# A change to a kernel

A Trainium2 kernel in raw Bass. Each change is traced through the code before it is run; then its result is given, and at the end why.

## The inputs

From the reference program:

~~~python
D_MODEL = 1024
BATCH = 1
SEQ = 1024
DEPTH = 2
SSM_HEADS = 16
SSM_HEAD_DIM = 64
SSM_INNER = SSM_HEADS * SSM_HEAD_DIM
SSM_GROUPS = 2
SSM_STATE = 128
SSM_CONV = 5
SSM_CHUNK = 128
SSM_XBC = SSM_INNER + 2 * SSM_GROUPS * SSM_STATE
POOL_WIDTH = D_MODEL
POOL_WINDOWS = (2, 4, 8, 16)
POOL_GROUP = POOL_WIDTH // len(POOL_WINDOWS)
EVEN_IN = SSM_INNER + SSM_XBC + 2 * SSM_HEADS + POOL_WIDTH
EVEN_MIX = SSM_INNER + POOL_WIDTH
ATT_HEADS = 8
ATT_HEAD_DIM = 64
ATT_BLOCK = 128
REL_BUCKETS = 32
REL_MAX_DIST = 128
FF = 2816
FF_CONV = 3
EPS = 1e-6
N_EVEN = (DEPTH + 1) // 2
N_ODD = DEPTH // 2
kernel_name = 'hybrid_ssd_pool_diffattn_encoder'
~~~

The reference program's inputs, by name, type and shape:

~~~text
x: float32 [1, 1024, 1024]
c: float32 [1, 1024]
norm_g: float32 [2, 4, 1024]
w_ada: float32 [2, 1024, 6144]
b_ada: float32 [2, 6144]
e_w_in: float32 [1, 1024, 3616]
e_conv_w: float32 [1, 5, 1536]
e_conv_b: float32 [1, 1536]
e_dt_bias: float32 [1, 2, 16]
e_a_log: float32 [1, 2, 16]
e_d_skip: float32 [1, 16]
e_ssm_norm: float32 [1, 1024]
e_pool_w: float32 [1, 4, 256, 256]
e_pool_scale: float32 [1, 1024]
e_w_out: float32 [1, 2048, 1024]
o_w_qkv: float32 [1, 1024, 3072]
o_lam_q1: float32 [1, 64]
o_lam_k1: float32 [1, 64]
o_lam_q2: float32 [1, 64]
o_lam_k2: float32 [1, 64]
o_subln: float32 [1, 128]
o_w_o: float32 [1, 1024, 1024]
rel_table: float32 [32, 8]
f_w_up: float32 [2, 1024, 5632]
f_conv_w: float32 [2, 3, 2816]
f_conv_b: float32 [2, 2816]
f_w_down: float32 [2, 2816, 1024]
~~~

## The kernel

This version passes the check below. Parts that the changes do not touch are left out, as marked.

~~~python
from contextlib import ExitStack
import numpy as np
import concourse.bass as bass
from concourse import mybir
P = 128
SEQ = 1024
D = 1024
KT = D // P
CH = SEQ // P
HALF = 512
SSM_HEADS, SSM_HEAD_DIM, SSM_GROUPS, SSM_STATE = 16, 64, 2, 128
HPG = SSM_HEADS // SSM_GROUPS
SSM_XBC = 1024 + 2 * SSM_GROUPS * SSM_STATE
POOL_WINDOWS = (2, 4, 8, 16)
ATT_HEADS, ATT_DH = 8, 64
# ... lines 16 to 25 left out
P_BADA, P_C, P_SSMN, P_PSC, P_SUBLN = 0, 96, 104, 112, 120
P_NG, P_CW = 0, 64
P_FCW, P_FCB, P_CB = 0, 66, 110
U_DT, U_U, U_XS, U_Z = 0, 1, 9, 21
U_OUTB, U_OUTA = 29, 37
# ... lines 31 to 35 left out
def build(nc, io, out):
    ctx = ExitStack()
    with ctx:
        base = (nc.sbuf_base + 31) // 32 * 32
        KB = 1024
        def at(name, kb, shape, dt=F32):
            return nc.alloc_sbuf_tensor_at(name, shape, dt, offset=base + int(kb * KB))
        def sem(name):
            return ctx.enter_context(nc.semaphore(name))
        X = at("x_res", 0, [P, KT, SEQ])
        Hh = at("h_hi", 32, [P, KT, SEQ], F32R)
        Hl = at("h_lo", 64, [P, KT, SEQ], F32R)
# ... lines 48 to 51 left out
        AR = 120
# ... lines 53 to 75 left out
        MS = AR + 82
        ident = at("ident", MS, [P, P])
        ones = at("ones", MS + 0.5, [P, P])
# ... lines 79 to 84 left out
        eps = at("eps", MS + 3.8125, [P, 8])
        lamv = at("lam_v", MS + 3.875, [P, 8])
        ada_r = [at("ada_part0", AR + 80.25, [P, 256]), at("ada_part1", MS + 4.25, [P, 256])]
        nlam = at("neg_lam", MS + 3.9375, [P, 8])
        NR = ADA_END - ADA_START
# ... lines 90 to 94 left out
        pG = ctx.enter_context(nc.psum_tensor("psum_gemm", [P, 2, 1024], F32))
        pM = ctx.enter_context(nc.psum_tensor("psum_misc", [P, 2, 1024], F32))
# ... lines 97 to 101 left out
        o_dram = scratch("o_scratch", [ATT_HEADS, P, SEQ])
# ... lines 103 to 197 left out
        def sums_pe(pe, tile, first=True, last=True):
            for c in range(CH):
                mm = pe.matmul(pM[:, 1, c:c + 1], tile[:, c * P:(c + 1) * P], ones[:, 0:1],
# ... lines 201 to 223 left out
        def shift_pe(pe, e, u, x):
            s = (u + x) % 2
            pe.wait_ge(s_lo, u + x + 1)
            for w in (w_hi, w_lo):
                for k in range(KT):
                    mm = pe.matmul(pG[:, 0, 2 * x:2 * x + 2], w[:, s, k * P:(k + 1) * P],
                                   bhl[:, e // 2 - 1, k], start=(w is w_hi and k == 0), stop=(w is w_lo and k == KT - 1),
                                   skip_group_check=True)
# ... lines 232 to 238 left out
        def unnormed_pe(pe, e, dst):
            n = e // 2 - 1
            pe.wait_ge(s_wf, 32 * (n + 1))
            def unit(k, x):
                for h in range(2):
                    c = slice(h * HALF, (h + 1) * HALF)
                    mm = pe.matmul(dst(x)[:, c], w_f[:, x, k * P:(k + 1) * P], Hf[:, k, c], start=(k == 0), stop=(k == KT - 1))
# ... lines 246 to 306 left out
        def norm(who, eng, e, src, a, b, between=None, after_first=None):
# ... lines 308 to 310 left out
            def lo(k, done):
# ... lines 312 to 788 left out
        def inproj_act(act):
# ... lines 790 to 792 left out
            def yp_evac(q):
# ... lines 794 to 798 left out
                act.activation(t[:, m, n * HALF:(n + 1) * HALF],
                               pM[:, (q % 3) // 2, (q % 3) % 2 * HALF:(q % 3) % 2 * HALF + HALF], ACT.Copy,
                               scale=par[:, 0, P_PSC + 2 * g + m:P_PSC + 2 * g + m + 1]).then_inc(s_ype, 1)
# ... lines 802 to 819 left out
            for j in range(12):
# ... lines 821 to 829 left out
                act.activation(ca[:, s], cp[:, s, 0:SEQ], ACT.Identity, bias=par[:, 2, P_CB + j:P_CB + j + 1],
                               scale=par[:, 1, P_CW + j:P_CW + j + 1]).then_inc(s_tap, 1)
                if j:
                    silu(j - 1)
            for j in range(8):
# ... lines 835 to 847 left out
                if j == 7:
                    act.wait_ge(s_cs2, 2)
                    act.activation(T2[0:32, :], pM[0:32, 0], ACT.Copy).then_inc(s_T2h, 1)
# ... lines 851 to 853 left out
        def inproj_dve(dve):
# ... lines 855 to 864 left out
            for j in range(8):
# ... lines 866 to 879 left out
                dve.scalar_tensor_tensor(pg[:, s], w[:, s, 8:8 + SEQ], 1.0 / POOL_WINDOWS[g],
                                         up[:, s, 8:8 + SEQ], ALU.mult, ALU.subtract).then_inc(s_pg, 1)
# ... lines 882 to 894 left out
            for j in range(8):
                if j == 7:
                    bias_dve(dve)
                if j == 7:
# ... lines 899 to 901 left out
                    dve.tensor_tensor(T2[32:64, :], pM[0:32, 0], T2[0:32, :].bitcast(F32), ALU.subtract).then_inc(s_T2l, 1)
# ... lines 903 to 953 left out
        s_oh, s_ol = sem("split_hi_done"), sem("split_lo_done")
        s_evb, s_accs = sem("outb_then_c11"), sem("acc_saved")
        def mods_pe(pe):
            pe.wait_ge(s_mods, 2)
            for m in range(2):
                mm = pe.transpose(pM[:, 1, m * NR:(m + 1) * NR], ada_r[1][0:NR, m * P:(m + 1) * P], ident[0:NR, 0:NR])
            mm.then_inc(s_red, 1)
# ... lines 961 to 971 left out
        def shift_splits(dve, ns, done):
# ... lines 973 to 978 left out
            for n in ns:
                dve.tensor_tensor(bhl[:, n, :, 1], shift(n), bhl[:, n, :, 0].bitcast(F32), ALU.subtract).then_inc(s_small, 1)
        NL = ADA_ALL - ADA_END
# ... lines 982 to 994 left out
        def late_turn_pe(pe):
            pe.wait_ge(s_mods, 5)
            for m in range(2):
                mm = pe.transpose(pG[:, 0, 768 + m * NL:768 + (m + 1) * NL], ada_rl[0:NL, m * P:(m + 1) * P],
                                  ident[0:NL, 0:NL])
            mm.then_inc(s_red, 1)
# ... lines 1001 to 1068 left out
        def ssd_loads(pool):
            pool.wait_ge(s_silu, 12)
            pool.dma_start(dtT[:], dt_dram).then_inc(s_sdl, 16)
            pool.dma_start(dskip[:], io["e_d_skip"].to_broadcast([P, 16])).then_inc(s_sdl, 16)
            pool.dma_start(dtb[:], io["e_dt_bias"].rearrange("a b c -> a (b c)").to_broadcast([P, 32])).then_inc(s_sdl, 16)
            pool.dma_start(alog[:], io["e_a_log"].rearrange("a b c -> a (b c)").to_broadcast([P, 32])).then_inc(s_sdl, 16)
        def ssd_consts(pool):
# ... lines 1076 to 1097 left out
            pool.tensor_copy(identR[:], ident[:]).then_inc(s_sc, 1)
# ... lines 1099 to 1114 left out
        def cumsum_pe(pe):
# ... lines 1116 to 1121 left out
            pe.matmul(pM[:, 0, 512:768], ones[:], aS[:], start=True, stop=True).then_inc(s_cs2, 1)
# ... lines 1123 to 1139 left out
        def xs_copy(act, c):
# ... lines 1141 to 1143 left out
            act.activation(xS[:, c], pM[:, 0], ACT.Copy).then_inc(s_xsc[c % 2], 1)
        def softplus_act(act):
            act.wait_ge(s_sp, 2)
            act.activation(sp_[:, 2], sp_[:, 1], ACT.Exp, scale=-1.0).then_inc(s_spe, 1)
# ... lines 1148 to 1154 left out
        def scores_act(act, g):
            act.wait_ge(s_bt, g + 2)
            act.activation(Gm[:, g], pM[:, 1 - g], ACT.Copy).then_inc(s_gm, 1)
# ... lines 1158 to 1188 left out
        def cumsum_dve(dve):
# ... lines 1190 to 1198 left out
            dve.tensor_tensor(arg[:, 0, :, b], totS[:, :, b], csS[:, :, b], ALU.subtract).then_inc(s_csc, 1)
            dve.tensor_tensor(arg[:, 1, :, f], totS[:, :, f], csS[:, :, f], ALU.subtract).then_inc(s_csc, 1)
# ... lines 1201 to 1261 left out
        def diag_act(act):
# ... lines 1263 to 1265 left out
            for h in range(SSM_HEADS):
                if h == 1:
                    scores_act(act, 1)
                for d in range(2):
# ... lines 1270 to 1272 left out
                    for c in range(CH):
                        last = act.activation(E_[:, h % 2, d, c * P:(c + 1) * P], pG[:, d, c * P:(c + 1) * P], ACT.Exp,
                                              bias=csb[:, c, 16 * d + h:16 * d + h + 1])
# ... lines 1276 to 1314 left out
        def off_pe(pe):
            def outb_half(j, part):
# ... lines 1317 to 1323 left out
                kw = (lambda k: pe.wait_ge(s_ol, k + 1)) if j == 0 else None
                mm = gemm_tile(pe, u, outb_ps(j), rh=Hh, rl=Hl, ks=range(4 * part, 4 * part + 4), k_wait=kw)
                if part == 1:
                    mm.then_inc(s_used, 1)
# ... lines 1328 to 1352 left out
        def off_act(act):
            for k in range(KT):
# ... lines 1355 to 1358 left out
                act.activation(Hh[:, k], yp_in[:, k], ACT.Copy).then_inc(s_oh, 1)
            for j in range(8):
# ... lines 1361 to 1364 left out
                act.activation(acc_o[:], outb_ps(j), ACT.Copy).then_inc(s_evb, 1)
# ... lines 1366 to 1398 left out
        def off_dve(dve):
            def yp_lo(k):
                dve.wait_ge(s_oh, k + 1)
                dve.tensor_tensor(Hl[:, k], yp_in[:, k], Hh[:, k].bitcast(F32), ALU.subtract).then_inc(s_ol, 1)
# ... lines 1403 to 1433 left out
        def outa_pe(pe):
# ... lines 1435 to 1445 left out
            def unit(j, ks):
                mm = gemm_tile(pe, U_OUTA + j, outa_ps(j), rh=Hh, rl=Hl, ks=ks)
                if ks[-1] == KT - 1:
                    mm.then_inc(s_used, 1)
# ... lines 1450 to 1454 left out
            for step in range(KT + OUTA_LAG):
# ... lines 1456 to 1462 left out
                if step == KT - 1:
# ... lines 1464 to 1474 left out
        def outa_act(act):
            act.wait_ge(s_used, U_OUTA)
            for k in range(KT):
                act.wait_ge(s_yz, k + 1)
                act.activation(Hh[:, k], O[:, k], ACT.Copy, scale=ssm_norm(k)).then_inc(s_nh, 1)
                act.activation(zT[:, k] if k else sq_sum[:], O[:, k], ACT.Square).then_inc(s_sq, 1)
# ... lines 1481 to 1486 left out
            act.activation(row_f[:], pM[:, 1], ACT.Copy).then_inc(s_rowc, 1)
# ... lines 1488 to 1493 left out
        def outa_dve(dve):
# ... lines 1495 to 1501 left out
            def lo(k):
                dve.wait_ge(s_nh, KT + k + 1)
                dve.scalar_tensor_tensor(Hl[:, k], O[:, k], ssm_norm(k), Hh[:, k].bitcast(F32), ALU.mult, ALU.subtract
# ... lines 1505 to 1512 left out
            for k in range(KT):
                lo(k)
# ... lines 1515 to 1540 left out
        PIECES = ([(x, q) for q in range(6) for x in (0, 1)] + [(u, q) for u in range(2, 8) for q in range(6)]
# ... lines 1542 to 1546 left out
        def unit_end(u):
            return RING_UP + max(m for m, piece in enumerate(PIECES) if piece[0] == u)
# ... lines 1549 to 1566 left out
        T1h, T1l, T2h, T2l = (at(n, 8 * i, [P, 4, HALF], F32R) for i, n in enumerate(("t1_hi", "t1_lo", "t2_hi", "t2_lo")))
# ... lines 1568 to 1573 left out
        res_x = [at(f"res_{16 + n}", o, [P, 2, HALF], F32R) for n, o in enumerate((AR + 28, AR + 32, 108, 116, 104, 112))]
# ... lines 1575 to 1609 left out
        def ring_hi(act, L, idx):
# ... lines 1611 to 1622 left out
            act.activation(Ah[:, idx % 7, 0:src.shape[1]], src, ACT.Copy).then_inc(s_wh, 1)
        def ring_lo(dve, L, idx):
# ... lines 1625 to 1627 left out
            dve.tensor_tensor(Al[:, idx % 7, 0:n], src, Ah[:, idx % 7, 0:n].bitcast(F32), ALU.subtract).then_inc(s_wl, 1)
        def resident(k):
# ... lines 1630 to 1632 left out
            return Hh[:, kt, c], Hl[:, kt, c]
        def res_free(act, L, r):
# ... lines 1635 to 1637 left out
            elif 4 <= k < 16:
                ge(act, s_pp, RING * L + 7 * (PAIRS - 1) + (1, 5, 7)[k // 4 - 1])
            elif 16 <= k < 18:
                ge(act, s_mul, 22 * (L + 1))
            elif k >= 20:
                ge(act, s_cb, 5 * PAIRS * (L + 1))
        def res_hi(act, L, r):
            res_free(act, L, r)
            ge(act, s_rl[r % 4], 16 * (11 * L + r // 4 + 1))
            act.activation(resident(r % 22)[0], res_raw[:, r % 4], ACT.Copy).then_inc(s_rh, 1)
        def res_lo(eng, L, r):
            h, l = resident(r % 22)
            ge(eng, s_rh, 44 * L + r + 1)
            eng.tensor_tensor(l, res_raw[:, r % 4], h.bitcast(F32), ALU.subtract).then_inc(res_lo_done(L, r)[0], 1)
# ... lines 1652 to 1654 left out
        def x_turn(pe, n):
# ... lines 1656 to 1661 left out
            for c in range(CH):
                last = pe.transpose(pG[:, n % 2, c * P:(c + 1) * P], X[:, n, c * P:(c + 1) * P], ident[:])
            last.then_inc(s_xT, 1)
        def x_copy(act, n):
            ge(act, s_xT, KT + n + 1)
            act.activation(x_t[:, n], pG[:, n % 2].rearrange("p (c q) -> p c q", c=CH), ACT.Copy).then_inc(s_xC, 1)
        def gate_row_pe(pe):
            ge(pe, s_xC, 2 * KT)
            for k in range(KT):
                last = pe.matmul(pG[:, 0, k * P:(k + 1) * P], coef[:, 7, k:k + 1].to_broadcast([P, P]), ident[:],
# ... lines 1672 to 1675 left out
        def ffn_pe(pe, L, u0):
            def up(t):
# ... lines 1678 to 1680 left out
                gemm_tile(pe, uu, pG[:, 0], rh=Hh, rl=Hl).then_inc(s_used, 1)
                ge(pe, s_lo, uu + 2)
                ge(pe, s_vev, 3 * L + t - 1)
                gemm_tile(pe, uu + 1, pG[:, 1], rh=Hh, rl=Hl).then_inc(s_used, 1)
            def product(idx, bank, right, ks, start, stop):
                slot = idx % 7
                ge(pe, s_wl, RING * L + idx + 1)
                for n, k in enumerate(ks):
                    bh, bl = right(k)
                    for w, b in ((Ah, bh), (Ah, bl), (Al, bh)):
                        mm = pe.matmul(bank, w[:, slot, n * P:(n + 1) * P], b, start=(start and n == 0 and w is Ah and b is bh),
                                       stop=(stop and n == len(ks) - 1 and w is Al), skip_group_check=True)
                mm.then_inc(s_pp, 1)
            def pair(p):
# ... lines 1695 to 1702 left out
                product(x, BANKS["a"], lambda k: (Hh[:, k, LO_], Hl[:, k, LO_]), ks, True, True)
# ... lines 1704 to 1717 left out
                product(x + 4, BANKS["a"], lambda k: (Hh[:, 4 + k, LO_], Hl[:, 4 + k, LO_]), ks, False, True)
# ... lines 1719 to 1722 left out
                product(x + 6, BANKS["c"], lambda k: (Hh[:, 4 + k, HI_], Hl[:, 4 + k, HI_]), ks, False, True)
            ge(pe, s_lo, u0 + 4)
            ready = normed(pe, 3 + 4 * L)
            for step in range(KT + LAG):
                for x in range(2):
                    k = step - LAG * x
# ... lines 1729 to 1734 left out
                    mm = gemm_tile(pe, u0 + 2 + x, pG[:, x], rh=Hh, rl=Hl, ks=(k,))
                    if k == KT - 1:
                        mm.then_inc(s_used, 1)
# ... lines 1738 to 1741 left out
            for m, (u, q) in enumerate(PIECES):
                n, ks = u // 8, range(4 * q, 4 * q + piece_k(q))
                first = m == 0 or all(v != u for v, _ in PIECES[:m])
                if first and u >= 3:
# ... lines 1746 to 1749 left out
                product(RING_UP + m, down_bank(u), resident, ks, first, RING_UP + m == unit_end(u))
# ... lines 1751 to 1768 left out
        def ffn_first_act(act, L, u0):
            ge(act, s_init, 10 + 4 * L)
            ge(act, s_pair, KT * (2 * L + 1))
            act.activation(gp[:, 1:1 + SEQ], pG[:, 0], ACT.Copy).then_inc(s_gev, 1)
            act.activation(v_raw[:], pG[:, 1], ACT.Copy).then_inc(s_raw, 1)
        def ffn_act(act, L, u0):
            b = mod_of(L, 3)
            def gate(t):
# ... lines 1777 to 1779 left out
                act.activation(gate_in(t)[:, 1:1 + SEQ], pG[:, 0], ACT.Copy).then_inc(s_gev, 1)
            def value(t):
# ... lines 1782 to 1784 left out
                act.activation(val[:], pG[:, 1], ACT.Copy).then_inc(s_vev, 1)
# ... lines 1786 to 1795 left out
            act.activation(T1h[:], O[:, 0:4, HI_], ACT.Copy).then_inc(s_th, 1)
# ... lines 1797 to 1800 left out
            for k in range(4):
                act.activation(T2h[:, k], O[:, 4 + k, HI_], ACT.Identity, bias=b(4 + k)).then_inc(s_th, 1)
# ... lines 1803 to 1807 left out
            for k in range(4):
                act.activation(T3h[:, k], O[:, k, LO_], ACT.Identity, bias=dbias[:, k:k + 1]).then_inc(s_th, 1)
# ... lines 1810 to 1813 left out
            act.activation(T4h, O[:, 4:8, LO_], ACT.Copy).then_inc(s_th, 1)
# ... lines 1815 to 1817 left out
            for x in range(RING):
                p, i = divmod(x, 7)
                g = PAIRS * L + p
                if x < RING_UP and i == 0:
# ... lines 1822 to 1824 left out
                    act.activation(s1_t[:], BANKS["a"], ACT.Copy).then_inc(s_s1, 1)
                if x < RING_UP and i == 4:
                    ge(act, s_pp, RING * L + x + 1)
                    act.activation(gp[:, 1:1 + HALF], BANKS["a"], ACT.Copy).then_inc(s_c11, 1)
# ... lines 1829 to 1840 left out
                if L and s == 47:
                    ge(act, s_R, 9)
                    ge(act, s_as, 16 * 44)
                    act.activation(g_row[:], pG[:, 0], ACT.Copy).then_inc(s_raw, 1)
# ... lines 1845 to 1847 left out
                for k in range(KT):
# ... lines 1849 to 1851 left out
                    if L:
                        act.activation(pG[:, 0], O[:, k], ACT.Square, accum_out=ss[:, k:k + 1]).then_inc(s_sq, 1)
                        ge(act, s_sq, KT * 8 + k + 1)
                        act.activation(std[:, k:k + 1], ss[:, k:k + 1], ACT.Sqrt, bias=eps[:, 0:1], scale=1.0 / D
                                       ).then_inc(s_std, 1)
                    else:
                        if k >= 3:
                            ge(act, s_addV, add_v[4] + k - 2)
                        act.activation(sq[:, k % 2] if k else sq_sum[:], O[:, k], ACT.Square).then_inc(s_sq, 1)
# ... lines 1861 to 1866 left out
        def ffn_dve(dve, L, u0):
# ... lines 1868 to 1888 left out
            def first():
# ... lines 1890 to 1908 left out
            def t_sum(n, out, other):
                if n:
                    ge(dve, s_tr, 4 * L + 1 + n)
                dve.tensor_tensor(out, out, other, ALU.subtract).then_inc(s_tr, 1)
            def step(p, n, out, bank, add):
                g = 5 * (PAIRS * L + p)
                ge(dve, s_cb, g + n)
                dve.tensor_tensor(out, bank, add[:], ALU.add).then_inc(s_cb, 1)
            def second_half(p):
                ge(dve, s_pp, RING * L + 7 * p + 7)
                ge(dve, s_c11, PAIRS * L + p + 1)
                step(p, 4, gp[:, 1 + HALF:1 + SEQ], BANKS["c"], u2_t)
                ge(dve, s_cb, 5 * (PAIRS * L + p) + 5)
                conv(p + STD)
            first()
# ... lines 1924 to 1927 left out
            dve.tensor_tensor(dbias[:], mods[:, L * 48 + 28:L * 48 + 32], mods[:, L * 48 + 24:L * 48 + 28], ALU.subtract
# ... lines 1929 to 1940 left out
            dve.tensor_tensor(O[:, 0:4, LO_], O[:, 4:8, HI_], O[:, 0:4, LO_], ALU.subtract).then_inc(s_t3, 1)
# ... lines 1942 to 1945 left out
            dve.tensor_tensor(T1l[:], O[:, 0:4, HI_], T1h[:].bitcast(F32), ALU.subtract).then_inc(s_tlO, 1)
            for k in range(4):
                ge(dve, s_th, 10 * L + 2 + k)
                i = dve.scalar_tensor_tensor(T2l[:, k], O[:, 4 + k, HI_], b(4 + k), T2h[:, k].bitcast(F32), ALU.add, ALU.subtract)
# ... lines 1950 to 1952 left out
            for k in range(4):
                ge(dve, s_th, 10 * L + 6 + k)
                i = dve.scalar_tensor_tensor(T3l[:, k], O[:, k, LO_], dbias[:, k:k + 1], T3h[:, k].bitcast(F32), ALU.add,
                                             ALU.subtract)
# ... lines 1957 to 1961 left out
            dve.tensor_tensor(T4l, O[:, 4:8, LO_], T4h.bitcast(F32), ALU.subtract).then_inc(s_tlO, 1)
            for i in range(1, 7):
                ring_lo(dve, L, i)
            for x in range(RING):
                p, i = divmod(x, 7)
                if x < RING_UP:
                    if i == 1:
                        ge(dve, s_pp, RING * L + x + 1)
                        ge(dve, s_s1, PAIRS * L + p + 1)
                        step(p, 0, u2_t[:], BANKS["b"], s1_t)
                        gated(p + STD - 1)
                    if i == 3:
                        ge(dve, s_pp, RING * L + x + 1)
                        step(p, 1, u3_t[:], BANKS["e"], u2_t)
                        step(p, 2, val[:, HI_], BANKS["c"], u3_t)
                    if i == 5:
                        ge(dve, s_pp, RING * L + x + 1)
                        step(p, 3, val[:, LO_], BANKS["d"], u3_t)
# ... lines 1980 to 1997 left out
                for u in range(16):
# ... lines 1999 to 2005 left out
                    elif n and j >= 2:
# ... lines 2007 to 2009 left out
        def finish(dve, c):
# ... lines 2011 to 2018 left out
            dve.reciprocal(rs[:, c:c + 1], std[:, c:c + 1]).then_inc(s_rs, 1)
# ... lines 2020 to 2023 left out
        def ffn_pool(pool, L):
            for p in range(PAIRS):
# ... lines 2026 to 2034 left out
                pool.tensor_tensor(S12[:, 1], S12[:, 0], w[:, LO_], ALU.subtract).then_inc(s_ps, 1)
                if p:
                    ge(pool, s_wl, RING * L + 7 * p - 3)
                pool.tensor_tensor(S34[:, 0], w[:, LO_], v[:, LO_], ALU.subtract).then_inc(s_ps, 1)
                if p:
                    ge(pool, s_wl, RING * L + 7 * p)
                ge(pool, s_ps, n + 2)
                pool.tensor_tensor(S34[:, 1], w[:, HI_], S12[:, 1], ALU.subtract).then_inc(s_ps, 1)
            for r in range(1, 44, 2):
                res_lo(pool, L, r)
# ... lines 2045 to 2064 stand in the diff
        s_kqh, s_kql, s_vt = sem("kq_hi_done"), sem("kq_lo_done"), sem("v_copied")
        s_vT, s_vh, s_vl = sem("v_transposed"), sem("v_hi_done"), sem("v_lo_done")
        s_strip2 = [sem("strip_loaded0"), sem("strip_loaded1")]
# ... lines 2068 to 2082 stand in the diff
            lo, cut, hi, at_end = qkv_range(g)
            if not at_end:
                return None
            q = cut // 24 - 1
            return q // 6 + 1, q % 6 // 2, q % 2
        def bank(h, j, n):
            if h:
# ... lines 2090 to 2096 left out
        def mms_pe(pe, h, j, n, i0, i1):
# ... lines 2098 to 2100 left out
            for i in range(i0, i1):
                k, x = i // 3, i % 3
                w = (w_hi, w_hi, w_lo)[x][:, s, k * P:(k + 1) * P]
                mm = pe.matmul(ps, w, (Hh, Hl, Hh)[x][:, k, c], start=(i == 0), stop=(i == 23))
            if i1 == 24:
                mm.then_inc(s_half if n == 0 else s_used, 1)
# ... lines 2107 to 2112 left out
        def att_first_act(act):
            act.wait_ge(s_pair, 2 * KT)
            for j in range(2):
                act.activation(t_kq[j][:], pG[:, 1 - j], ACT.Copy, scale=(1.0, -ATT_DH ** -0.5)[j]).then_inc(s_raw, 1)
# ... lines 2117 to 2125 left out
        def att_pe(pe):
# ... lines 2127 to 2129 left out
            def piece(lo, hi):
                while lo < hi:
                    q, i0 = lo // 24, lo % 24
                    h, j, n = q // 6 + 1, q % 6 // 2, q % 2
                    i1 = min(24, i0 + hi - lo)
                    if i0 == 0:
                        if n == 0:
                            pe.wait_ge(s_lo, U_ATT + 3 * h + j + 1)
                        if n == 1 and j < 2 or n == 0 and j:
                            pe.wait_ge(s_kql, 4 * h + 2 * j + n)
                        elif n == 1:
                            pe.wait_ge(s_vt, 2 * h + 1)
                        elif h >= 2:
                            pe.wait_ge(s_vt, 2 * h)
                    mms(h, j, n, i0, i1)
                    lo += i1 - i0
            def scores(g):
# ... lines 2147 to 2153 left out
                for n in range(2):
                    for x, (q, k) in enumerate(((qh, kh), (ql, kh), (qh, kl))):
                        for m in range(2):
                            r = slice(64 * m, 64 * m + 64)
                            mm = pe.matmul(pM[:, m, n * HALF:(n + 1) * HALF], q[r, b * P:(b + 1) * P],
                                           k[r, n * HALF:(n + 1) * HALF], start=(x == 0), stop=(x == 2))
                            if n == 1 and x == 2:
                                mm.then_inc(s_qk, 1)
            def step(src, done, reader, value):
                if last_T[0]:
                    pe.wait_ge(*last_T[0])
                for c in range(CH):
# ... lines 2166 to 2189 stand in the diff
                ready(k)
                for n in range(2):
                    mms(0, 2, n, 3 * k, 3 * k + 3)
            scores(0)
            v_step(0)
            scores(1)
            for g in range(-1, NB):
# ... lines 2197 to 2216 stand in the diff
                c = slice(n * HALF, (n + 1) * HALF)
                act.activation(qk[h % 2][(2, 0)[j]][:, c], bank(h, j, n), ACT.Copy, scale=(1.0, -ATT_DH ** -0.5)[j]
# ... lines 2219 to 2228 stand in the diff
                split_hi(act, u)
            def probs(g):
                s8 = g % 8
                for m in range(2):
                    act.wait_ge(s_add, 2 * g + m + 1)
# ... lines 2234 to 2267 stand in the diff
            for n in range(2):
                v_copy(0, n)
            next_w(U_ATT + 4)
# ... lines 2271 to 2303 stand in the diff
            act.activation(Hh[:, k], o_raw[:, k], ACT.Copy).then_inc(s_oh, 1)
        def att_dve(dve):
            def kq_lo(h, j, n):
                c = slice(n * HALF, (n + 1) * HALF)
                i = (2, 0)[j]
                dve.wait_ge(s_kqh, 4 * h + 2 * j + n + 1)
                dve.scalar_tensor_tensor(qk[h % 2][i + 1][:, c], bank(h, j, n), (1.0, -ATT_DH ** -0.5)[j],
                                         qk[h % 2][i][:, c].bitcast(F32), ALU.mult, ALU.subtract).then_inc(s_kql, 1)
            def add_bias(g):
                h, b = g // CH, g % CH
                for m in range(2):
                    dve.wait_ge(s_qk, 2 * g + m + 1)
                    if m == 0 and b == 0:
                        dve.wait_ge(s_strip2[h % 2], 16 * (h // 2 + 1))
                    if m == 0 and g >= 3:
                        dve.wait_ge(s_aT, g - 2)
                    if m == 1 and g >= 2:
                        dve.wait_ge(s_a, g - 1)
                    t = E0[:, g % 3] if m == 0 else E1[:, g % 2]
                    dve.tensor_tensor_reduce(out=t, in0=pM[:, m],
# ... lines 2324 to 2353 stand in the diff
                                  v_hl[:, h % 2, :, 0].bitcast(F32), ALU.subtract).then_inc(s_vl, 1)
            for j in range(2):
                dve.wait_ge(s_kqh, 2 * j + 2)
                i = (2, 0)[j]
                dve.scalar_tensor_tensor(qk[0][i + 1][:], t_kq[j][:], c_in[:, j:j + 1], qk[0][i][:].bitcast(F32), ALU.add,
                                         ALU.subtract).then_inc(s_kql, 2)
            split_lo(dve, U_ATT + 4)
# ... lines 2361 to 2369 stand in the diff
                    a_lo(g)
                if e and e[1] < 2:
# ... lines 2372 to 2389 stand in the diff
        def att_pool(pool):
            def load_strip(h):
                if h >= 2:
                    pool.wait_ge(s_add, 2 * CH * (h - 1))
                pool.dma_start(strip[h % 2][:], skew_dram[h]).then_inc(s_strip2[h % 2], 16)
            pool.wait_ge(s_fs, 32)
            ge(pool, s_pp, RING)
# ... lines 2397 to 2412 stand in the diff
                    pool.dma_start(o_raw[:, 0:6], o_dram[0:6].rearrange("k p s -> p k s")).then_inc(s_ord[0], 16)
                if h == 6:
                    pool.wait_ge(s_os, 112)
                    pool.dma_start(o_raw[:, 6], o_dram[6]).then_inc(s_ord[1], 16)
        LAST = ATT_HEADS - 1
        def wo_pe(pe):
            pe.wait_ge(s_add, 2 * NB)
            def unit(j, ks):
                if ks[0] == 0:
                    pe.wait_ge(s_lo, U_WO + j + 1)
                    if j >= 2:
                        pe.wait_ge(s_eva, 8 + j - 1)
# ... lines 2425 to 2441 stand in the diff
                act.wait_ge(s_eva, 8 + j + 1)
# ... lines 2443 to 2450 stand in the diff
                if j < 7:
                    split_lo(dve, U_WO + j + 2)
                if j:
                    o_square_dve(dve, 6, j)
            split_lo(dve, U_WO + 9)
        def out_sp(sp):
# ... lines 2457 to 2523 left out
def shape_tables():
# ... lines 2525 to 2532 left out
    for g, w in enumerate(POOL_WINDOWS):
        lo, hi = np.clip(pos - w // 2, 0, SEQ), np.clip(pos - w // 2 + w, 0, SEQ)
        edge[g] = w / (hi - lo).astype(np.float32)
# ... lines 2536 to 2549 left out
~~~

## The check

Each version is built for the chip and then run in the instruction-level simulator with its race detector on. The run must end, and the outputs must be finite and agree with the reference within bounds. A version can fail by a data race, a semaphore race, a deadlock, NaN or inf, wrong values, a read of memory that it has not written, or a refusal by the build. The simulator fills memory that was never written with NaN and refuses most reads of bytes that still belong to an earlier tile.

## Change 1, to the kernel above

~~~diff
--- before.py
+++ after.py
@@ -2045,20 +2045,17 @@
         qk = [[at(f"{n}{x}_{i}", (AR, 0)[i] + 4 * j, [P, SEQ], F32R)
                for j, (n, x) in enumerate((("q_", "hi"), ("q_", "lo"), ("k_", "hi"), ("k_", "lo")))] for i in range(2)]
         strip = [at(f"bias_strip{i}", AR + 16 + 7.5 * i, [P, STRIP]) for i in range(2)]
-        o_t = at("o_head", AR + 31, [P, 2, CH, P])
+        o_f = at("o_head_T", AR + 31, [P, SEQ])
+        r_t = at("o_factor_T", AR + 35, [P, SEQ])
         v_t = at("v_T", AR + 39, [P, SEQ])
         E0 = at("probs_a", AR + 43, [P, 3, SEQ])
         E1 = at("probs_b", AR + 55, [P, 2, SEQ])
-        aT = at("att_T", AR + 63, [P, 2, 2, CH, P], F32R)
-        o_p = at("o_part", AR + 79, [P, 2, P])
-        junk = at("square_out", AR + 80, [P, P])
+        aT = at("att_T", AR + 63, [P, 2, CH, 2, P], F32R)
+        o_sq = at("o_squares", AR + 79, [P, 2 * P])
         mn = at("neg_max", AR + 80.5, [P, 8, 2])
         sums = at("prob_sums", AR + 80.5625, [P, 8, 2])
         inv = at("inv_sums", AR + 80.625, [P, 8, 2])
         ratio = at("sum_ratio", AR + 80.6875, [P, 8, 2])
-        o_ss = at("o_squares", AR + 80.75, [P, 2, 8])
-        o_sd = at("o_std", AR + 80.8125, [P, 2, 8])
-        o_rs = at("o_rstd", AR + 80.875, [P, 2, 8])
         v_hl = at("v_split", 16, [P, 2, CH, 2, P], F32R)
         o_raw = at("o_raw", 64, [P, KT, SEQ])
         s_half = sem("qkv_first_half")
@@ -2068,15 +2065,15 @@
         s_qk, s_add, s_pe, s_r, s_a = (sem("scores_done"), sem("bias_added"), sem("probs_done"), sem("ratio_steps"),
                                        sem("maps_combined"))
         s_aT, s_aTh, s_aTl, s_av = sem("att_transposed"), sem("att_T_hi_done"), sem("att_T_lo_done"), sem("av_done")
-        s_op, s_on, s_osq, s_osd, s_ors = (sem("o_part_copied"), sem("o_summed"), sem("o_squared"), sem("o_std_done"),
-                                           sem("o_rstd_done"))
-        s_of, s_oT, s_oe, s_os, s_ord = (sem("o_normed"), sem("o_transposed"), sem("o_copied"), sem("o_saved"),
-                                         [sem("o_reloaded0"), sem("o_reloaded1")])
+        s_asc, s_on, s_oms, s_osd, s_ors = (sem("map_scaled"), sem("o_squared"), sem("o_square_sums"), sem("o_std_done"),
+                                            sem("o_rstd_done"))
+        s_of, s_omc, s_os, s_ord = (sem("o_normed"), sem("o_square_sums_copied"), sem("o_saved"),
+                                    [sem("o_reloaded0"), sem("o_reloaded1")])
         NB = ATT_HEADS * CH
-        QM = 18
-        O_STD, O_STEP = 2, 4
+        NQPAIR = NB // 2
+        QPAIRS = CH // 2
         def qkv_range(g):
-            lo, hi = min(max(QM * (g + 1), 0), 144 * (ATT_HEADS - 1)), min(max(QM * (g + 2), 0), 144 * (ATT_HEADS - 1))
+            lo, hi = (min(36 * (i // 2) + 24 * (i % 2), 144 * (ATT_HEADS - 1)) for i in (g + 1, g + 2))
             cut = hi // 24 * 24
             return (lo, cut, hi, True) if cut > lo else (lo, hi, hi, False)
         def ended(g):
@@ -2166,24 +2163,26 @@
                     mm = pe.transpose(pG[:, 1, c * P:(c + 1) * P], src(c), ident[:])
                 mm.then_inc(done, 1)
                 last_T[0] = (reader, value)
-            def av(g):
-                h, i = g // CH, g % 2
-                pe.wait_ge(s_aTl, g + 1)
+            def av(p):
+                h = p // QPAIRS
+                pe.wait_ge(s_aTl, 2 * p + 2)
                 pe.wait_ge(s_vl, h + 1)
-                if g >= 1:
-                    pe.wait_ge(s_on, g)
-                o = pG[:, 0, 256 * i:256 * i + 256]
+                if p >= 1:
+                    pe.wait_ge(s_omc, p)
                 for c in range(CH):
-                    pe.matmul(o, aT[:, i, 0, c], v_hl[:, h % 2, c], start=(c == 0), stop=False, skip_group_check=True)
-                    mm = pe.matmul(o[:, 0:P], aT[:, i, 1, c], v_hl[:, h % 2, c, 0], start=False, stop=(c == CH - 1),
-                                   skip_group_check=True)
+                    for x, (v, a) in enumerate(((0, 0), (0, 1), (1, 0))):
+                        mm = pe.matmul(pG[:, 0, 0:256], v_hl[:, h % 2, c, v], aT[:, a, c].rearrange("p s q -> p (s q)"),
+                                       start=(c == 0 and x == 0), stop=(c == CH - 1 and x == 2), skip_group_check=True)
                 mm.then_inc(s_av, 1)
+            def square_sums(p):
+                pe.wait_ge(s_on, p + 1)
+                if p >= 1:
+                    pe.wait_ge(s_omc, p)
+                pe.matmul(pG[:, 0, 256:512], ones[:], o_sq[:], start=True, stop=True, skip_group_check=True
+                          ).then_inc(s_oms, 1)
             def v_step(h):
                 pe.wait_ge(s_vt, 2 * h + 2)
                 step(lambda c: v_t[:, c * P:(c + 1) * P], s_vT, s_vl, h + 1)
-            def o_step(h):
-                pe.wait_ge(s_of, h + 1)
-                step(lambda c: o_t[:, h % 2, c], s_oT, s_oe, h + 1)
             pe.wait_ge(s_lo, U_ATT + 3)
             ready = normed(pe, 5)
             for k in range(KT):
@@ -2197,20 +2196,22 @@
                 lo, cut, hi, at_end = qkv_range(g)
                 if 0 <= g < NB - 2:
                     scores(g + 2)
+                if g >= 2 and g % 2 == 0:
+                    av(g // 2 - 1)
                 if g >= 0:
+                    if g % CH == 0 and g:
+                        first = min(lo + 6, hi)
+                        piece(lo, first)
+                        lo = first
                     pe.wait_ge(s_a, g + 1)
                     step(lambda c: E0[:, g % 3, c * P:(c + 1) * P], s_aT, s_aTl, g + 1)
-                if at_end:
-                    piece(lo, cut)
-                    lo = cut
-                if g >= 1:
-                    av(g - 1)
+                if g >= 3 and g % 2:
+                    square_sums((g - 3) // 2)
                 piece(lo, hi)
                 if g >= 0 and g % CH == CH - 1 and g + 1 < NB:
                     v_step((g + 1) // CH)
-                if g >= CH and g % CH == O_STEP:
-                    o_step(g // CH - 1)
-            av(NB - 1)
+            av(NQPAIR - 1)
+            square_sums(NQPAIR - 1)
         def att_act(act):
             def kq_hi(h, j, n):
                 group_done(act, h, j, n)
@@ -2219,10 +2220,8 @@
                                ).then_inc(s_kqh, 1)
             def v_copy(h, n):
                 group_done(act, h, 2, n)
-                if h >= 2:
-                    act.wait_ge(s_os, 16 * (h - 1))
-                elif h == 1:
-                    act.wait_ge(s_vT, 1)
+                if h:
+                    act.wait_ge(s_vT, h)
                 act.activation(v_t[:, n * HALF:(n + 1) * HALF], bank(h, 2, n), ACT.Copy).then_inc(s_vt, 1)
             def next_w(u):
                 act.wait_ge(s_used, u - 1)
@@ -2234,34 +2233,38 @@
                     t = E0[:, g % 3] if m == 0 else E1[:, g % 2]
                     act.activation(t, t, ACT.Exp, bias=mn[:, s8, m:m + 1], scale=-1.0, accum_out=sums[:, s8, m:m + 1]
                                    ).then_inc(s_pe, 1)
+            def scale(g):
+                act.wait_ge(s_r, 2 * g + 2)
+                act.activation(E0[:, g % 3], E0[:, g % 3], ACT.Copy, scale=inv[:, g % 8, 0:1]).then_inc(s_asc, 1)
             def a_hi(g):
                 act.wait_ge(s_aT, g + 1)
                 if g >= 2:
-                    act.wait_ge(s_av, g - 1)
-                act.activation(aT[:, g % 2, 0], pG[:, 1].rearrange("p (c q) -> p c q", c=CH), ACT.Copy).then_inc(s_aTh, 1)
-            def o_part(g):
-                act.wait_ge(s_av, g + 1)
-                if g >= 2:
-                    act.wait_ge(s_on, g - 1)
-                i = g % 2
-                act.activation(o_p[:, i], pG[:, 0, 256 * i + P:256 * i + 2 * P], ACT.Copy, scale=inv[:, g % 8, 0:1]
-                               ).then_inc(s_op, 1)
-            def o_square(g):
-                h, b = g // CH, g % CH
-                act.wait_ge(s_on, g + 1)
-                act.activation(junk[:], o_t[:, h % 2, b], ACT.Square, accum_out=o_ss[:, h % 2, b:b + 1]).then_inc(s_osq, 1)
+                    act.wait_ge(s_av, g // 2)
+                act.activation(aT[:, 0, :, g % 2], pG[:, 1].rearrange("p (c q) -> p c q", c=CH), ACT.Copy).then_inc(s_aTh, 1)
+            def o_evac(p):
+                h, i = p // QPAIRS, p % QPAIRS
+                act.wait_ge(s_av, p + 1)
+                if h and i == 0:
+                    act.wait_ge(s_of, h)
+                act.activation(o_f[:, 256 * i:256 * i + 256], pG[:, 0, 0:256], ACT.Copy)
+                if p >= 1:
+                    act.wait_ge(s_oms, p)
+                act.activation(o_sq[:], pG[:, 0, 0:256], ACT.Square).then_inc(s_on, 1)
+            def sums_copy(p):
+                h, i = p // QPAIRS, p % QPAIRS
+                act.wait_ge(s_oms, p + 1)
+                if h and i == 0:
+                    act.wait_ge(s_os, 16 * h)
+                act.activation(r_t[:, 256 * i:256 * i + 256], pG[:, 0, 256:512], ACT.Copy).then_inc(s_omc, 1)
             def o_std(h):
-                act.wait_ge(s_osq, CH * (h + 1))
-                act.activation(o_sd[:, h % 2], o_ss[:, h % 2], ACT.Sqrt, bias=eps[:, 0:1], scale=1.0 / P).then_inc(s_osd, 1)
+                act.wait_ge(s_omc, QPAIRS * (h + 1))
+                act.activation(r_t[:], r_t[:], ACT.Sqrt, bias=eps[:, 0:1], scale=1.0 / P).then_inc(s_osd, 1)
             def v_hi(h):
                 act.wait_ge(s_vT, h + 1)
                 if h == 0:
                     act.wait_ge(s_xsp, X_BACK + 16)
                 act.activation(v_hl[:, h % 2, :, 0], pG[:, 1].rearrange("p (c e) -> p c e", c=CH), ACT.Copy
                                ).then_inc(s_vh, 1)
-            def o_copy(h):
-                act.wait_ge(s_oT, h + 1)
-                act.activation(v_t[:], pG[:, 1], ACT.Copy, scale=nlam[:, 4:5]).then_inc(s_oe, 1)
             for j in range(2):
                 act.wait_ge(s_small, AT_KQ + j + 2)
                 act.activation(qk[0][(2, 0)[j]][:], t_kq[j][:], ACT.Identity, bias=c_in[:, j:j + 1]).then_inc(s_kqh, 2)
@@ -2271,33 +2274,33 @@
             probs(0)
             v_hi(0)
             probs(1)
+            scale(0)
             for g in range(-1, NB):
                 e = ended(g)
+                if 0 <= g < NB - 1:
+                    scale(g + 1)
                 if g >= 0:
                     a_hi(g)
                 if e and e[1] < 2:
                     kq_hi(*e)
                 elif e:
                     v_copy(e[0], e[2])
-                if g >= 2:
-                    o_square(g - 2)
-                if g >= 1:
-                    o_part(g - 1)
                 if 0 <= g < NB - 2:
                     probs(g + 2)
+                if g >= 2 and g % 2 == 0:
+                    o_evac(g // 2 - 1)
+                if g >= 3 and g % 2:
+                    sums_copy((g - 3) // 2)
                 if e and e[2]:
                     next_w(U_ATT + 3 * e[0] + e[1] + 2)
                 if g >= 0 and g % CH == CH - 1 and g + 1 < NB:
                     v_hi((g + 1) // CH)
-                if g >= CH and g % CH == O_STD:
+                if g > CH and g % CH == 1:
                     o_std(g // CH - 1)
-                if g >= CH and g % CH == O_STEP:
-                    o_copy(g // CH - 1)
                 if g > NB - CH:
                     o_hi(act, g - NB + CH - 1)
-            o_square(NB - 2)
-            o_part(NB - 1)
-            o_square(NB - 1)
+            o_evac(NQPAIR - 1)
+            sums_copy(NQPAIR - 1)
             o_std(ATT_HEADS - 1)
         def o_hi(act, k):
             act.wait_ge(s_ord[k == 6], 16)
@@ -2324,30 +2327,25 @@
                                              in1=strip[h % 2][:, (CH - 1 - b) * P:(CH - 1 - b) * P + SEQ], scale=1.0,
                                              scalar=3.0e38, op0=ALU.add, op1=ALU.min, accum_out=mn[:, g % 8, m:m + 1]
                                              ).then_inc(s_add, 1)
-            def combine(g):
+            def factors(g):
                 s8 = g % 8
                 dve.wait_ge(s_pe, 2 * g + 2)
                 dve.reciprocal(inv[:, s8], sums[:, s8]).then_inc(s_r, 1)
                 dve.wait_ge(s_r, 2 * g + 1)
-                dve.scalar_tensor_tensor(ratio[:, s8, 0:1], sums[:, s8, 0:1], nlam[:, 0:1], inv[:, s8, 1:2], ALU.mult,
-                                         ALU.mult).then_inc(s_r, 1)
-                dve.wait_ge(s_r, 2 * g + 2)
-                dve.scalar_tensor_tensor(E0[:, g % 3], E1[:, g % 2], ratio[:, s8, 0:1], E0[:, g % 3], ALU.mult, ALU.add
+                dve.tensor_tensor(ratio[:, s8, 0:1], nlam[:, 0:1], inv[:, s8, 1:2], ALU.mult).then_inc(s_r, 1)
+            def combine(g):
+                dve.wait_ge(s_asc, g + 1)
+                dve.scalar_tensor_tensor(E0[:, g % 3], E1[:, g % 2], ratio[:, g % 8, 0:1], E0[:, g % 3], ALU.mult, ALU.add
                                          ).then_inc(s_a, 1)
             def a_lo(g):
                 dve.wait_ge(s_aTh, g + 1)
-                dve.tensor_tensor(aT[:, g % 2, 1], pG[:, 1].rearrange("p (c q) -> p c q", c=CH),
-                                  aT[:, g % 2, 0].bitcast(F32), ALU.subtract).then_inc(s_aTl, 1)
-            def o_sum(g):
-                h, b, i = g // CH, g % CH, g % 2
-                dve.wait_ge(s_op, g + 1)
-                if h >= 2 and b == 0:
-                    dve.wait_ge(s_oT, h - 1)
-                dve.scalar_tensor_tensor(o_t[:, h % 2, b], pG[:, 0, 256 * i:256 * i + P], inv[:, g % 8, 0:1], o_p[:, i],
-                                         ALU.mult, ALU.add).then_inc(s_on, 1)
-            def o_rstd(h):
+                dve.tensor_tensor(aT[:, 1, :, g % 2], pG[:, 1].rearrange("p (c q) -> p c q", c=CH),
+                                  aT[:, 0, :, g % 2].bitcast(F32), ALU.subtract).then_inc(s_aTl, 1)
+            def o_norm(h):
                 dve.wait_ge(s_osd, h + 1)
-                dve.reciprocal(o_rs[:, h % 2], o_sd[:, h % 2]).then_inc(s_ors, 1)
+                dve.reciprocal(r_t[:], r_t[:]).then_inc(s_ors, 1)
+                dve.wait_ge(s_ors, h + 1)
+                dve.scalar_tensor_tensor(r_t[:], o_f[:], nlam[:, 4:5], r_t[:], ALU.mult, ALU.mult).then_inc(s_of, 1)
             def v_lo(h):
                 dve.wait_ge(s_vh, h + 1)
                 dve.tensor_tensor(v_hl[:, h % 2, :, 1], pG[:, 1].rearrange("p (c e) -> p c e", c=CH),
@@ -2361,9 +2359,12 @@
             add_bias(0)
             v_lo(0)
             add_bias(1)
+            factors(0)
             combine(0)
             for g in range(-1, NB):
                 e = ended(g)
+                if 0 <= g < NB - 1:
+                    factors(g + 1)
                 if 0 <= g < NB - 2:
                     add_bias(g + 2)
                 if g >= 0:
@@ -2372,18 +2373,15 @@
                     kq_lo(*e)
                 if 0 <= g < NB - 1:
                     combine(g + 1)
-                if g >= 1:
-                    o_sum(g - 1)
                 if e and e[2]:
                     split_lo(dve, U_ATT + 3 * e[0] + e[1] + 2)
                 if g >= 0 and g % CH == CH - 1 and g + 1 < NB:
                     v_lo((g + 1) // CH)
-                if g >= CH and g % CH == O_STD:
-                    o_rstd(g // CH - 1)
+                if g > CH and g % CH == 2:
+                    o_norm(g // CH - 1)
                 if g > NB - CH:
                     o_lo(dve, g - NB + CH - 1)
-            o_sum(NB - 1)
-            o_rstd(ATT_HEADS - 1)
+            o_norm(ATT_HEADS - 1)
         def o_lo(dve, k):
             dve.wait_ge(s_oh, KT + k + 1)
             dve.tensor_tensor(Hl[:, k], o_raw[:, k], Hh[:, k].bitcast(F32), ALU.subtract).then_inc(s_ol, 1)
@@ -2397,16 +2395,12 @@
             load_strip(0)
             load_strip(1)
             for h in range(ATT_HEADS):
-                pool.wait_ge(s_ors, h + 1)
-                pool.tensor_tensor(o_t[:, h % 2], o_t[:, h % 2],
-                                   o_rs[:, h % 2].rearrange("p (c o) -> p c o", o=1).to_broadcast([P, CH, P]), ALU.mult
-                                   ).then_inc(s_of, 1)
                 if h + 2 < ATT_HEADS:
                     load_strip(h + 2)
                 if h == ATT_HEADS - 1:
                     break
-                pool.wait_ge(s_oe, h + 1)
-                pool.dma_start(o_dram[h], v_t[:]).then_inc(s_os, 16)
+                pool.wait_ge(s_of, h + 1)
+                pool.dma_start(o_dram[h], r_t[:]).then_inc(s_os, 16)
                 if h == 5:
                     pool.wait_ge(s_used, U_WO)
                     pool.wait_ge(s_os, 96)
@@ -2425,17 +2419,12 @@
                 return gemm_tile(pe, U_WO + j, pM[:, j % 2], rh=Hh, rl=Hl, ks=ks,
                                  k_wait=(lambda k: pe.wait_ge(s_ol, KT + k + 1)) if j == 0 else None)
             unit(0, range(0, LAST))
-            pe.wait_ge(s_of, ATT_HEADS)
-            pe.wait_ge(s_aTl, NB)
-            for c in range(CH):
-                mm = pe.transpose(pG[:, 1, c * P:(c + 1) * P], o_t[:, LAST % 2, c], ident[:])
-            mm.then_inc(s_oT, 1)
             unit(0, range(LAST, KT)).then_inc(s_used, 1)
             for j in range(1, 8):
                 unit(j, range(KT)).then_inc(s_used, 1)
         def wo_act(act):
-            act.wait_ge(s_oT, ATT_HEADS)
-            act.activation(Hh[:, LAST], pG[:, 1], ACT.Copy, scale=nlam[:, 4:5]).then_inc(s_oh, 1)
+            act.wait_ge(s_of, ATT_HEADS)
+            act.activation(Hh[:, LAST], r_t[:], ACT.Copy).then_inc(s_oh, 1)
             def ready(j):
                 act.wait_ge(s_used, U_WO + j + 1)
                 split_hi(act, U_WO + j + 2)
@@ -2443,8 +2432,7 @@
             o_squares_act(act, 6, ready)
         def wo_dve(dve):
             dve.wait_ge(s_oh, 2 * KT)
-            dve.scalar_tensor_tensor(Hl[:, LAST], pG[:, 1], nlam[:, 4:5], Hh[:, LAST].bitcast(F32), ALU.mult, ALU.subtract
-                                     ).then_inc(s_ol, 1)
+            dve.tensor_tensor(Hl[:, LAST], r_t[:], Hh[:, LAST].bitcast(F32), ALU.subtract).then_inc(s_ol, 1)
             for j in range(8):
                 dve.wait_ge(s_used, U_WO + j + 1)
                 dve.tensor_copy(O[:, j], pM[:, j % 2]).then_inc(s_eva, 1)
~~~

### Trace

1. Hunks in order.
 - Buffers: `o_t`, `o_p`, `junk`, `o_ss`, `o_sd` and `o_rs` go. `o_f`, `r_t` and `o_sq` arrive. `aT` becomes `[P, 2, CH, 2, P]`.
 - Semaphores: `s_op`, `s_osq`, `s_oT` and `s_oe` go. `s_asc`, `s_oms` and `s_omc` arrive, and `s_on` now means squares done.
 - `qkv_range` has alternating steps of 24 and 12.
 - PE: `av(p)` works per query pair, `square_sums` is new, and `o_step` goes.
 - ACT: `scale`, `o_evac` and `sums_copy` are new. `o_std` works in place on `r_t`, and the `v_copy` wait changes.
 - DVE: `factors` is split from `combine`, and `o_norm` replaces `o_sum` and `o_rstd`.
 - Pool: the multiply goes, and the store reads `r_t`.
 - Output projection: the last head comes straight from `r_t`.

2. Space. `o_f` takes AR+31..35, `r_t` 35..39, then `v_t` from 39. `aT` is 2·8·2·128·4 = 16 KiB at 63..79, and `o_sq` is 1 KiB at 79..80, below `mn` at 80.5. Nothing overlaps or grows.

3. Operands of `av`. The stationary operand `v_hl[:, h % 2, c, v]` is [keys, 128]. The moving operand `aT[:, a, c]` is [keys, 2, 128], contiguous, merged to 256 columns. The output is [value dim, 256 queries], 1 KiB in one bank. The pairs (0,0), (0,1), (1,0) are hi·hi, hi·lo and lo·hi, the same three products as before. Evacuation to `256 * i` with s = g%2 puts query block g at column (g%8)·128, which is correct. Both operands are F32R, while `square_sums` uses F32 `ones` and F32 `o_sq`. Legal.

4. Arithmetic. Before: inv0·(E0 + s0·nlam·inv1·E1). Now: inv0·E0 + nlam·inv1·E1. These are equal. `ones` sums squares over partitions, now the 128 value dims, and every partition gets the sum. Sqrt with `scale=1.0 / P` and eps, the reciprocal, and a multiply by `o_f` and `nlam[:, 4:5]` follow. The old `o_copy` applied that column with value dims on partitions too. Correct.

5. Does `has_written` break a sum? `start` clears bits over the whole bank × quadrants (Trainium skill, PSUM page). `av` and `square_sums` share the first bank of `pG[:, 0]`. `av(p)` ends before `square_sums(p)` in PE order, and the latter is one matmul. No group is open across another's start.

6. Bank collisions there. `av(p)` waits `s_omc` ≥ p, so `sums_copy(p-1)` has read; that read lies behind `o_evac(p-1)` in the ACT FIFO. `square_sums(p)` waits `s_on` ≥ p+1, so both reads of `o_evac(p)` are complete. ACT reads only after `s_av` or `s_oms`. DVE no longer reads this bank. Each handoff has its wait.

7. Is single-buffered `aT` overwritten early? `a_hi(2)` waits `s_av` ≥ 1, and `av(0)` is issued at g=2 before `step(2)`. `a_hi(3)` waits for 1 as well and fills the other half. `a_hi(63)` waits for 31, that is `av(30)`. `av(p)` waits `s_aTl` ≥ 2p+2, so both halves are split. `a_lo` follows `s_aTh`. Safe.

8. The scale chain. Prologue: `factors(0)` raises `s_r` to 2, `scale(0)` raises `s_asc` to 1, then `combine(0)`. At g, `factors(g+1)` needs `s_pe` 2g+4, from `probs(g+1)` of iteration g-1 (prologue when g=0). `scale(g+1)` needs `s_r` 2g+4, which that `factors` gives. `combine(g+1)` needs `s_asc` g+2. The DVE write of `ratio` is covered for its DVE reader, since `s_asc` follows `s_r`. The E0 rewrite in `add_bias(g+2)` still waits `s_aT` ≥ g.

9. Projection ranges. g=-1: 0–24, ends q=0. g=0: 24–36. g=1: 36–60, ends q=1. g=2: 60–72, ends q=2. g=3: 72–96, q=3. g=4: 96–108. g=5: 108–132, q=4. g=6: 132–144, q=5. g=7: 144–168, q=6. At most one end per trip, and 144 in 8 trips. g=54 reaches 1008.

10. Does PE starting q=2 inside trip 1 hang? It waits `s_kql` 6, from `kq_lo` for q=1, which ACT and DVE do in trip 1 after `a_hi(1)`/`a_lo(1)`. `step(1)` precedes the piece, and `add_bias(3)` needs `scores(3)`, issued first. At g=5, q=5 waits `s_vt` 3 from `v_copy(1,0)`, which depends only on earlier PE work. At g=8 `piece(168, 174)` starts q=7 and waits `s_kql` 9, given in trip 7. No cycle. Weights: q=4 needs `s_lo` U_ATT+6, from the split in trip 1.

11. Do early head writes hit `qk` still being read? q=6 (head 2) ends at g=7, while `scores(7)` was issued at g=5 on the same PE queue, whose matmuls complete in order. Head 1's first K write moves to g=-1 and lands in KB 8–12, under X. `v_hi(0)` waits `s_xsp` before the ACT loop, as it preceded this write before. What that count covers is left out.

12. `o_f` reuse. `o_evac(4h)` at g=8h+2 waits `s_of` h, raised by `o_norm(h-1)`, last in the DVE's trip 8h+2. Is that circular? Before it DVE needs `scale(g+1)`, `a_hi(g)` and `kq_hi` for q%6=2, all ahead of `o_evac` in ACT's trip. `split_lo` would need the later `next_w`, but only for n=1 ends, at g≡1,3,6. With n=0 at 2 it is absent. PE's `av(4h)` needs `s_omc` 4h from trip 8h+1. The cycle does not form.

13. `r_t` reuse. `o_std(h-1)` at 8h+1 waits `s_omc` 4h, filled by the `sums_copy(4h-1)` just before it. `sums_copy(4h)` at 8h+3 waits `s_os` 16h. Pool's store h-1 waits `s_of` h, with `load_strip(h+1)` needing `s_add` 16h, already past. At h=5 Pool also waits `s_used` U_WO, met at g=54; store 6 follows at about g=58, before `sums_copy(28)` at 59. Only one store is in flight on `s_os`, so the counts are exact.

14. `o_sq`: the rewrite waits `s_oms` ≥ p, after `square_sums(p-1)`. The un-incremented `o_f` write sits before the incremented Square; the PSUM page gives ScalarE a strict FIFO queue, and `s_omc`/`s_osd` come later still, so DVE's read of `o_f` is ordered.

15. `v_t`, `v_hl`. `v_copy(h)` waits `s_vT` h, the end of `v_step(h-1)`; `o_copy` no longer borrows `v_t`. `v_hi(h)` at g=8h-1 follows `a_hi`, which waited `s_av` ≥ 4h-1, past all of head h-2.

16. The tail. After g=63 PE runs `av(31)` (`s_aTl` 64, `s_omc` 31 from ACT's trip 63) and `square_sums(31)`. ACT runs `o_evac(31)`, `sums_copy(31)` and `o_std(7)`. DVE gives `s_of` 8. `wo_act` then writes `Hh[:, 7]`, raises `s_oh` to 2·KT, and `wo_dve` writes the low part and raises `s_ol`. PE's `k_wait` for k=7 matches. Whether a left-out line names a removed semaphore cannot be seen.

17. Weighing. No fault appears in the printed lines. The riskiest new access is `o_evac` overwriting `o_f` beside `o_norm`, closed by `act.wait_ge(s_of, h)`, with the shared bank closed by `pe.wait_ge(s_omc, p)`. The forecast is a pass, with residual doubt on the earlier write over X and on left-out lines.

Verdict before the run: it passes the check (chance of passing: 86 in 100).

### Result

The version passed the check. It also gave the right result on a Trainium2 chip.

## Why change 1 passed

A near version failed with a data race:

~~~text
PsumBankConflict: PSUM bank conflict (core 0): Activation READ(psum_gemm) and the earlier PE WRITE(psum_gemm) both use PSUM bank 0, partitions 0-31, and nothing orders them: the earlier instruction is PE instruction #6344 and engine Activation is only synchronized with PE instructions through #6325.
Prior Instruction I-8622 :  PE Matmult out=[dt.float32@psum_gemm_set:[[2048, 128], [1, 256]]] in=[dt.float32r@att_T_181_set+512:[[4096, 128], [1, 256]], dt.float32r@v_split_187_set+512:[[4096, 128], [1, 128]]] start_tensor_calc=False stop_tensor_calc=False tile_size=(128, 128) tile_position=(0, 0) 
[cut]
~~~

From that version to this one:

~~~diff
--- before.py
+++ after.py
@@ -2169,5 +2169,5 @@
                 pe.wait_ge(s_vl, h + 1)
                 if p >= 1:
-                    pe.wait_ge(s_on, p)
+                    pe.wait_ge(s_omc, p)
                 for c in range(CH):
                     for x, (v, a) in enumerate(((0, 0), (0, 1), (1, 0))):
@@ -2201,6 +2201,7 @@
                 if g >= 0:
                     if g % CH == 0 and g:
-                        piece(lo, lo + 6)
-                        lo += 6
+                        first = min(lo + 6, hi)
+                        piece(lo, first)
+                        lo = first
                     pe.wait_ge(s_a, g + 1)
                     step(lambda c: E0[:, g % 3, c * P:(c + 1) * P], s_aT, s_aTl, g + 1)
~~~

`pG[:, 0]` holds `av`'s output in columns 0 to 255 and the square sums in 256 to 511. Together they are 512 fp32, exactly one 2 KiB bank, so a handoff between PE and ACT must cover both halves. The place most easily broken is the start of `av(p)`, at trip 2p+2, because `square_sums(p-1)` was issued one trip earlier and its reader `sums_copy(p-1)` may still be running.

`pe.wait_ge(s_omc, p)` closes it. `s_omc` is incremented by that copy, which also stands behind `o_evac(p-1)` on ACT.

The near version waited on `s_on` there. That semaphore counts only the Square in `o_evac`, which runs before `square_sums(p-1)` can start, so nothing held `av(p)` back from the later read. Its message names PE #6344 writing 256 columns of `psum_gemm` from `att_T` and `v_split`, both at offset 512. That is the first matmul at c = 2 inside `av`. The message does not name the Activation read, but its count fits `sums_copy(p-1)`. In trip 4, 12 matmuls of `scores` and 6 of `av(1)` lie between the last matmul of trip 3's projection piece and that matmul, so that projection matmul, for which `kq_hi` waits ahead of `sums_copy(0)`, is PE #6325, the last one that Activation had waited for. The other hunk, with `min(lo + 6, hi)`, matters only at g = 56, where the near version would call `piece(1008, 1014)`; it does not touch the waits of `av`.

The rule is the PSUM page's: two engines on one bank × quadrant collide even at disjoint columns. The message applies the same rule. The near version has no chip run shown; by that page its overlap could raise `PSUM_COLLISION`.

The trace in hindsight. The forecast was right. Step 6 decided it: `av(p)` waits `s_omc` ≥ p, so `sums_copy(p-1)` has read bank 0, and `square_sums(p)` waits `s_on` ≥ p+1. The first of these two waits is the one the near version lacked. One detail of step 12 is too broad: `o_norm` is not last in DVE's trip at g = 58, where `o_lo` follows it, but what follows cannot delay `s_of`. The counts recompute: `a_hi(63)` waits for 31, the last projection ends at g = 54 with 1008, and store 6 needs `s_of` 7, given at g = 58.

Step 11 left open what `s_xsp` covers for the earlier K write over X, and step 16 left open removed semaphore names in omitted lines. The build and the race-checked run settle both for the simulator, and the chip run gave the right result. The banks returned by `bank(h, j, n)` for h ≥ 1 are also unprinted, and the trace did not flag that.

To carry over. When a change puts two results with separate readers into the two halves of one PSUM bank, check that each PE write to either half waits for the last reader of both, not just the reader of its own half.
